# GpSimd waits across the per-trip block-diagonal, mask, state and new-conv copies, and the schedule of the cache pass-through copies on the ScalarE queue

A Trainium2 kernel in raw Bass, reviewed for correctness before it was run.

## The reference

~~~python
import math
import jax, jax.numpy as jnp
from jax import lax
import numpy as np
D_MODEL = 1024
BATCH = 1
SEQ = 512
DEPTH = 1
DEC_BATCH = 8
DEC_SEQ = 8
PAST_LEN = 2048
PAGE_SIZE = 128
D_MIX = D_MODEL
D_ATT = D_MIX // 2
D_CONV = D_MIX - D_ATT
HEAD_DIM = 64
N_HEADS = D_ATT // HEAD_DIM
CONV_WIDTH = 3
DILATED_PAIRS = ((128, 1), (512, 4), (2048, 16))
MAX_WINDOW = max(w for w, _ in DILATED_PAIRS)
Q_BLOCK = 128
LN_EPS = 1e-5
DEEPNORM_ALPHA = (2.0 * DEPTH) ** 0.25
DEEPNORM_BETA = (8.0 * DEPTH) ** -0.25
SPLIT_SIZES = (D_ATT, D_ATT, D_ATT, D_ATT, D_CONV, D_CONV, D_CONV, D_CONV)
D_IN = sum(SPLIT_SIZES)
kernel_name = "hymba_dilated_swa_shortconv_step"
def _dilated_branch(q, k_all, v_all, window, dilation, offset):
    b, t, h, dh = q.shape
    n_keys = window // dilation + 1
    qb = math.gcd(t, Q_BLOCK)
    n_blk = t // qb
    dist = dilation * jnp.arange(n_keys, dtype=jnp.int32)
    scale = dh ** -0.5
    def block(start):
        q_blk = lax.dynamic_slice_in_dim(q, start, qb, axis=1)
        q_idx = offset + start + jnp.arange(qb, dtype=jnp.int32)
        idx = q_idx[:, None] - dist[None, :]
        valid = idx >= 0
        idx = jnp.maximum(idx, 0)
        k_g = jnp.take(k_all, idx, axis=1)
        v_g = jnp.take(v_all, idx, axis=1)
        s = jnp.einsum('bqhd,bqjhd->bhqj', q_blk, k_g).astype(jnp.float32) * scale
        s = jnp.where(valid[None, None], s, -jnp.inf)
        lse = jax.nn.logsumexp(s, axis=-1)
        p = jnp.exp(s - lse[..., None]).astype(v_all.dtype)
        o = jnp.einsum('bhqj,bqjhd->bqhd', p, v_g)
        return o, lse
    o, lse = lax.map(block, jnp.arange(n_blk, dtype=jnp.int32) * qb)
    o = jnp.moveaxis(o, 0, 1).reshape(b, t, h, dh)
    lse = jnp.transpose(lse, (1, 0, 3, 2)).reshape(b, t, h)
    return o, lse
def _dilated_attention(q, k_all, v_all, offset):
    outs, lses = [], []
    for window, dilation in DILATED_PAIRS:
        o, lse = _dilated_branch(q, k_all, v_all, window, dilation, offset)
        outs.append(o)
        lses.append(lse)
    wts = jax.nn.softmax(jnp.stack(lses, axis=0), axis=0)
    return jnp.einsum('rbth,rbthd->bthd', wts.astype(q.dtype), jnp.stack(outs, axis=0))
def _layer_norm(x, g, b):
    xf = x.astype(jnp.float32)
    mu = jnp.mean(xf, axis=-1, keepdims=True)
    var = jnp.mean(jnp.square(xf - mu), axis=-1, keepdims=True)
    y = (xf - mu) * lax.rsqrt(var + LN_EPS) * g.astype(jnp.float32) + b.astype(jnp.float32)
    return y.astype(x.dtype)
def _hybrid_layer(x, k_past, v_past, conv_past, w_in, conv_w, w_out, ln_g, ln_b):
    bsz, t, _ = x.shape
    proj = jnp.einsum('btd,de->bte', x, w_in)
    q, k, v, g_att, gb, gc, hh, g_conv = jnp.split(
        proj, [int(s) for s in np.cumsum(SPLIT_SIZES)[:-1]], axis=-1)
    q = q.reshape(bsz, t, N_HEADS, HEAD_DIM)
    k = k.reshape(bsz, t, N_HEADS, HEAD_DIM)
    v = v.reshape(bsz, t, N_HEADS, HEAD_DIM)
    if k_past is None:
        k_all, v_all, offset = k, v, 0
    else:
        k_all = jnp.concatenate([k_past, k], axis=1)
        v_all = jnp.concatenate([v_past, v], axis=1)
        offset = k_past.shape[1]
    o_att = _dilated_attention(q, k_all, v_all, offset).reshape(bsz, t, D_ATT)
    att = o_att * jax.nn.silu(g_att)
    u = gc * hh
    u_pad = jnp.concatenate([conv_past.astype(u.dtype), u], axis=1)
    y_conv = conv_w[0] * u_pad[:, 0:t]
    for j in range(1, CONV_WIDTH):
        y_conv = y_conv + conv_w[j] * u_pad[:, j:j + t]
    z = gb * y_conv * jax.nn.silu(g_conv)
    mix = jnp.concatenate([att, z], axis=-1)
    out = jnp.einsum('bte,ed->btd', mix, w_out)
    y = _layer_norm(DEEPNORM_ALPHA * x + out, ln_g, ln_b)
    n_all = k_all.shape[1]
    keep = min(MAX_WINDOW, n_all)
    new_k = k_all[:, n_all - keep:]
    new_v = v_all[:, n_all - keep:]
    new_conv = u_pad[:, t:]
    return y, new_k, new_v, new_conv
def setup_inputs(seed: int = 0) -> dict:
    key = jax.random.key(seed)
    ks = jax.random.split(key, 10)
    win_buf = min(MAX_WINDOW, PAST_LEN)
    x_prompt = jax.random.normal(ks[0], (BATCH, SEQ, D_MODEL), jnp.float32)
    x_sample = jax.random.normal(ks[1], (DEC_BATCH, DEC_SEQ, D_MODEL), jnp.float32)
    cache_k = jax.random.normal(ks[2], (DEC_BATCH, win_buf, N_HEADS, HEAD_DIM), jnp.float32)
    cache_v = jax.random.normal(ks[3], (DEC_BATCH, win_buf, N_HEADS, HEAD_DIM), jnp.float32)
    state_conv = jax.random.normal(ks[4], (DEC_BATCH, CONV_WIDTH - 1, D_CONV), jnp.float32)
    w_in = jax.random.normal(ks[5], (D_MODEL, D_IN), jnp.float32) * D_MODEL ** -0.5
    conv_w = jax.random.normal(ks[6], (CONV_WIDTH, D_CONV), jnp.float32) * CONV_WIDTH ** -0.5
    w_out = jax.random.normal(ks[7], (D_MIX, D_MODEL), jnp.float32) * (D_MIX ** -0.5) * DEEPNORM_BETA
    ln_g = 1.0 + 0.1 * jax.random.normal(ks[8], (D_MODEL,), jnp.float32)
    ln_b = 0.01 * jax.random.normal(ks[9], (D_MODEL,), jnp.float32)
    return {"x_prompt": x_prompt, "x_sample": x_sample, "cache_k": cache_k,
            "cache_v": cache_v, "state_conv": state_conv, "w_in": w_in,
            "conv_w": conv_w, "w_out": w_out, "ln_g": ln_g, "ln_b": ln_b}
def reference(x_prompt, x_sample, cache_k, cache_v, state_conv, w_in, conv_w, w_out, ln_g, ln_b):
    y_prompt = x_prompt
    y_sample = x_sample
    conv0 = jnp.zeros((x_prompt.shape[0], CONV_WIDTH - 1, D_CONV), x_prompt.dtype)
    for _layer in range(DEPTH):
        y_prompt, new_k_prompt, new_v_prompt, new_conv_prompt = _hybrid_layer(
            y_prompt, None, None, conv0, w_in, conv_w, w_out, ln_g, ln_b)
        y_sample, new_k_sample, new_v_sample, new_conv_sample = _hybrid_layer(
            y_sample, cache_k, cache_v, state_conv, w_in, conv_w, w_out, ln_g, ln_b)
    return (y_prompt, y_sample, new_k_prompt, new_v_prompt, new_conv_prompt,
            new_k_sample, new_v_sample, new_conv_sample)
_drawn_inputs = setup_inputs
def setup_inputs(seed=0):
    import zlib
    import numpy as np
    out = dict(_drawn_inputs(seed))
    spreads = {}
    factors = {'ln_b': 5.739}
    for name, (base, spread) in spreads.items():
        noise = np.random.default_rng([zlib.crc32(name.encode()), seed]).standard_normal(out[name].shape)
        drawn = base * np.exp(spread * noise) if base else spread * noise
        out[name] = __import__('jax').numpy.asarray(drawn.astype(out[name].dtype))
    for name, factor in factors.items():
        out[name] = (out[name] * factor).astype(out[name].dtype)
    return out
~~~

## The kernel before

This version failed with a data race:

~~~text
RaceCondition: Serialization hazard (Pool instruction with Q7 core 0 reading SBUF partitions 64-79 then Pool instruction with Q7 core 4 reading SBUF partitions 64-79): the earlier instruction is Pool instruction #8 and engine Pool is only synchronized with Pool instructions through #6 when the current instruction issues; two Q7 cores both reading, or both writing, the same 16 SBUF partitions at the same time can corrupt data and hang the Pool engine (seen on trn2 hardware). Make the Pool engine wait for the earlier instruction's completion before it issues the current one.
Earlier instruction:
I-284 :  PL TensorCopy out=[dt.float32@q_bd_set+32776:[[512, 64], [144, 4], [64, 2], [1, 8]]] in=[dt.float32@qk_set+295424:[[4608, 64], [576, 4], [1, 16]]]  update:S[qbd_done]++1
Current instruction:
I-285 :  PL TensorCopy out=[dt.float32@mask_s_set+1280:[[1344, 128], [1, 64]]] in=[dt.float32@mask_new_set:[[256, 128], [1, 64]]]  update:S[masked_new]++1
~~~

Parts that the change does not touch are left out, as marked.

~~~python
from contextlib import ExitStack
import numpy as np
import concourse.bass as bass
from concourse import mybir
P = 128
D_MODEL = 1024
SEQ = 512
DEC_BATCH = 8
DEC_SEQ = 8
PAST_LEN = 2048
N_HEADS = 8
HEAD_DIM = 64
D_ATT = N_HEADS * HEAD_DIM
CONV_WIDTH = 3
PAIRS = ((128, 1), (512, 4), (2048, 16))
LN_EPS = 1e-5
ALPHA = 2.0 ** 0.25
SCALE = HEAD_DIM ** -0.5
NS = DEC_BATCH * DEC_SEQ
NT = SEQ + NS
HALF = NT // 2
HP_LEFT = SEQ - HALF
KT = D_MODEL // P
NHP = D_ATT // P
NPAIR = DEC_BATCH // 2
QKV_TILES = 3 * NHP
ROUND_TILES = 5
W_TILES = QKV_TILES + NPAIR * ROUND_TILES
USED_TILES = 10
USED = USED_TILES * P
REST = PAST_LEN - USED
REST_ROWS = DEC_BATCH * REST * D_ATT // (256 * 1024)
S_COLS = USED + NS
K_PIECES = 4
K_COLS = USED // K_PIECES
K_SLOT = NHP * 2 * K_COLS
V_PIECES = 10
V_SLOTS = 6
QT = SEQ // P
X_CHUNKS = ((0, 1), (1, 3), (3, 5), (5, 7), (7, 8))
PAD_COLS = 2 + SEQ + DEC_BATCH * (2 + DEC_SEQ)
NEG = -1e30
BIG = 3e38
F32 = mybir.dt.float32
F32R = mybir.dt.float32r
ALU = mybir.AluOpType
ACT = mybir.ActivationFunctionType
AX_X = mybir.AxisListType.X
MIX_ORDER = (4, 5, 6, 7, 0, 1, 2, 3)
MIX_SPLITS = [(NHP, 2 * NHP, 0, P), (0, NHP, 0, P)] + [(0, 2 * NHP, t * P, (t + 1) * P) for t in range(1, QT)] \
# ... lines 51 to 53 left out
def layer_step(nc, d):
    with ExitStack() as ctx:
        def sb(name, shape, dt=F32, stack=ctx):
            return stack.enter_context(nc.sbuf_tensor(name, shape, dt))
        def bank(name):
            return ctx.enter_context(nc.psum_tensor(name, [P, 512], F32))
        def sem(name):
            return ctx.enter_context(nc.semaphore(name))
# ... lines 62 to 121 left out
        vt_done, vt_read, vn_read = sem("vt_done"), sem("vt_read"), sem("vn_read")
        zeroed, qbd_done, masked_new, padded = sem("zeroed"), sem("qbd_done"), sem("masked_new"), sem("padded")
        u_done, y_step, y_done, z_done, new_conv_done = (
            sem("u_done"), sem("y_step"), sem("y_done"), sem("z_done"), sem("new_conv_done"))
        k_used, v_used = sem("k_used"), sem("v_used")
        pr_scores, pr_masked, pr_exp, pr_inv, pr_norm = (
# ... lines 128 to 130 left out
            sem("s_masked"), sem("s_max"), sem("s_exp"), sem("s_inv"), sem("s_norm"))
        s_turned, s_moved, s_pv, s_out = sem("s_turned"), sem("s_moved"), sem("s_pv"), sem("s_out")
        so_turned, so_moved, s_mixed = sem("so_turned"), sem("so_moved"), sem("s_mixed")
        g_exp, g_step = sem("g_exp"), sem("g_step")
        m_hi_done, m_lo_done, wo_hi_done, wo_lo_done = (
            sem("m_hi_done"), sem("m_lo_done"), sem("wo_hi_done"), sem("wo_lo_done"))
        o_done, r_done, ln_step, ln_sqrt, ln_scaled, ln_done = (
            sem("o_done"), sem("r_done"), sem("ln_step"), sem("ln_sqrt"), sem("ln_scaled"), sem("ln_done"))
        x_raw = k_buf[:, 0:KT * NT]
        v_stage = [gcs, zb]
        u_s = u_pad[:, 2 + SEQ:].rearrange("p (b t) -> p b t", t=2 + DEC_SEQ)
        y_s = y_pad[:, 2 + SEQ:].rearrange("p (b t) -> p b t", t=2 + DEC_SEQ)
        negmax_pr, sum_pr, inv_pr = stat[:, 0:2], stat[:, 2:4], stat[:, 4:6]
        negmax_p, negmax_s, sum_s, inv_s = stat[:, 6:10], stat[:, 10:11], stat[:, 11:12], stat[:, 28:29]
        bn, mv, rstd = stat[:, 12:24], stat[:, 24:26], stat[:, 26:27]
        std = stat[:, 27:28]
        def tile0(i):
            return QKV_TILES + ROUND_TILES * i
        def width(u):
            return (QT - u) * P
        def out_banks(t):
            return (px[0], px[1]) if t % 2 == 0 else (pt[1], po)
        def qbd_copy_ap(e):
            a = q_bd[e * 64:e * 64 + 64, e * 8:e * 8 + 8]
            return bass.AP(tensor=a.tensor, offset=a.offset, ap=[[NHP * P, 64], [P + 16, NHP], [64, 2], [1, 8]])
        def diagonal_ap(e):
            a = pt[0][e * 64:e * 64 + 64, e * 8:e * 8 + 8]
            return bass.AP(tensor=a.tensor, offset=a.offset, ap=[[512, 64], [P + 16, NHP], [64, 2], [1, 8]])
        block = ctx.enter_context(nc.Block())
        @block.sync
        def _(sp):
            def load_w(tile):
                slot = tile % 2
                if tile >= 2:
                    sp.wait_ge(w_lo_done, tile - 1)
                sp.dma_start(w_raw[:, slot * 1024:(slot + 1) * 1024],
                             d["w_tiles"][tile * P:(tile + 1) * P, :]).then_inc(w_in[slot], 16)
            def load_k(i, c):
                n = K_PIECES * i + c
                if n >= 2:
                    sp.wait_ge(k_used, n - 1)
                sp.dma_start(k_buf[:, n % 2 * K_SLOT:(n % 2 + 1) * K_SLOT],
                             d["k_used"][n * P:(n + 1) * P, :]).then_inc(k_in[n % 2], 16)
            def load_v(i, n):
                n += V_PIECES * i
                slot = n % V_SLOTS
                if n >= V_SLOTS:
                    sp.wait_ge(v_used, n - V_SLOTS + 1)
                sp.dma_start(v_buf[:, slot * 1024:(slot + 1) * 1024],
                             d["v_used"][n * P:(n + 1) * P, :]).then_inc(v_in[slot], 16)
            load_w(0)
            for n, (k0, k1) in enumerate(X_CHUNKS):
                c = slice(k0 * NT, k1 * NT)
                sp.dma_start(x_raw[:, c], d["xT"][:, c]).then_inc(x_in[n], 16)
            load_w(1)
            for tensor, name in ((ident, "ident"), (mask_pr, "mask_pr"), (mask_new, "mask_new"), (state, "state"),
                                 (conv_w, "conv_w")):
                sp.dma_start(tensor[:, :], d[name]).then_inc(small_in, 16)
            sp.dma_start(mask_s[:, 0:USED], d["mask_s"]).then_inc(small_in, 16)
            for tile in range(2, QKV_TILES):
                load_w(tile)
                if tile == 3:
                    sp.wait_ge(x_lo_done, len(X_CHUNKS))
                    load_k(0, 0)
                if tile == 5:
                    load_k(0, 1)
                if tile >= 6:
                    load_v(0, tile - 6)
            load_w(QKV_TILES)
            load_w(QKV_TILES + 1)
            sp.wait_ge(pj_read[0], 2 * NHP)
            sp.wait_ge(pj_read[1], 2 * NHP)
            sp.dma_start(d["kT_new"], qk[:, NHP * NT:]).then_inc(kv_out, 16)
            sp.wait_ge(vt_read, NHP)
            sp.dma_start(d["v_prompt"].rearrange("(t p) n -> p t n", p=P),
                         v_rows[:, :].rearrange("p (t n) -> p t n", t=QT)).then_inc(kv_out, 16)
            sp.wait_ge(vn_read, NHP)
            sp.dma_start(d["v_sample"], v_new[:, :]).then_inc(kv_out, 16)
            for i in range(NPAIR):
                t0 = tile0(i)
                last = i == NPAIR - 1
                load_w(t0 + 2)
                load_w(t0 + 3)
                load_k(i, 2)
                load_k(i, 3)
                load_w(t0 + 4)
                if not last:
                    load_k(i + 1, 0)
                    load_w(t0 + 5)
                    load_k(i + 1, 1)
                    load_w(t0 + 6)
                    for n in range(6, 10):
                        load_v(i, n)
                    for n in range(0, 6):
                        load_v(i + 1, n)
            sp.wait_ge(kv_out, 48)
            sp.wait_ge(k_used, K_PIECES * NPAIR)
            sp.wait_ge(s_masked, K_PIECES * NPAIR)
            sp.wait_ge(pr_pv, QT * NPAIR)
            v_before = {3: (6, 7), 5: (8, 9)}
            for n in range(KT):
                for v in v_before.get(n, ()):
                    load_v(NPAIR - 1, v)
                sp.dma_start(wo_raw[:, n * 2048 + 1024:(n + 1) * 2048],
                             d["w_out"][n * P:(n + 1) * P, :]).then_inc(wo_in[n], 16)
            sp.wait_ge(s_pv, NPAIR)
            sp.dma_start(y_t[0:1, :], d["ln_gb"]).then_inc(ln_in, 16)
            sp.wait_ge(new_conv_done, 2 * NPAIR)
            sp.dma_start(d["new_conv"], new_conv[:, :]).then_inc(conv_out, 16)
            for t in range(QT + 1):
                rows = P if t < QT else NS
                if t >= 2:
                    sp.wait_ge(r_done, 2 * (t - 1))
                sp.dma_start(x_res[0:rows, t % 2 * 1024:(t % 2 + 1) * 1024],
                             d["x_rows"][t * P:t * P + rows, :]).then_inc(res_in[t % 2], 16)
                if t >= 1:
                    sp.wait_ge(ln_done, t)
                    sp.dma_start(d["y"][(t - 1) * P:t * P, :],
                                 y_t[:, (t - 1) % 2 * 1024:((t - 1) % 2 + 1) * 1024]).then_inc(y_out[(t - 1) % 2], 16)
            sp.wait_ge(ln_done, QT + 1)
            sp.dma_start(d["y"][SEQ:NT, :], y_t[0:NS, QT % 2 * 1024:(QT % 2 + 1) * 1024]).then_inc(y_out[QT % 2], 16)
            sp.wait_ge(y_out[0], 16 * 3)
            sp.wait_ge(y_out[1], 16 * 2)
            sp.wait_ge(conv_out, 16)
            sp.wait_ge(copied, 16 * (2 * REST_ROWS + NPAIR * (K_PIECES + V_PIECES // 2)))
        @block.gpsimd
        def _(pool):
            pool.memset(q_bd[:, :], 0.0).then_inc(zeroed, 1)
            pool.memset(u_pad[:, 0:2], 0.0).then_inc(zeroed, 1)
            pool.wait_ge(zeroed, 2)
            pool.wait_ge(small_in, 96)
            for h in range(2):
                pool.wait_ge(pj_read[h], 2 * NHP)
            for i in range(NPAIR):
                if i:
                    pool.wait_ge(k_used, K_PIECES * i)
                for e in range(2):
                    src = qk[e * 64:e * 64 + 64, 0:NHP * NT].rearrange("p (h t) -> p h t", t=NT)[
                        :, :, SEQ + 16 * i:SEQ + 16 * i + 16].rearrange("p h (b q) -> p h b q", b=2)
                    pool.tensor_copy(qbd_copy_ap(e), src).then_inc(qbd_done, 1)
                if i:
                    pool.wait_ge(s_masked, K_PIECES * i)
                pool.tensor_copy(mask_s[:, USED:], mask_new[:, i * NS:(i + 1) * NS]).then_inc(masked_new, 1)
                if i:
                    pool.wait_ge(y_done, i)
                pool.tensor_copy(u_s[:, :, 0:2], state[:, i * 2 * DEC_BATCH:(i + 1) * 2 * DEC_BATCH]
                                 .rearrange("p (b t) -> p b t", t=2)).then_inc(padded, 1)
                pool.wait_ge(u_done, i + 1)
                pool.wait_ge(pj_read[1], tile0(i) + 2)
                pool.tensor_copy(new_conv[:, i * 18:i * 18 + 2], u_pad[:, SEQ:SEQ + 2]).then_inc(new_conv_done, 1)
                pool.tensor_copy(new_conv[:, i * 18 + 2:i * 18 + 18].rearrange("p (b t) -> p b t", t=2),
                                 u_s[:, :, DEC_SEQ:DEC_SEQ + 2]).then_inc(new_conv_done, 1)
            pool.wait_ge(ln_in, 16)
            pool.partition_broadcast(ln_g[:, :], y_t[0:1, 0:D_MODEL]).then_inc(ln_spread, 1)
            pool.partition_broadcast(ln_b[:, :], y_t[0:1, D_MODEL:]).then_inc(ln_spread, 1)
        @block.scalar
        def _(act):
            def split_hi(tile):
                slot = tile % 2
                act.wait_ge(w_in[slot], 16 * (tile // 2 + 1))
                if tile >= 2:
                    act.wait_ge(pj_done[1], tile - 1)
                c = slice(slot * 1024, (slot + 1) * 1024)
                nc.scalar.copy(w_hi[:, c], w_raw[:, c]).then_inc(w_hi_done, 1)
            split_hi(0)
            for n, (k0, k1) in enumerate(X_CHUNKS):
                c = slice(k0 * NT, k1 * NT)
                act.wait_ge(x_in[n], 16)
                nc.scalar.copy(x_hi[:, c], x_raw[:, c]).then_inc(x_hi_done, 1)
            split_hi(1)
            def copy_rest(n):
                name = ("k_rest", "v_rest")[n % 2]
                rows = slice(n // 2 * 256, (n // 2 + 1) * 256)
                act.dma_start(d[name + "_out"][rows, :], d[name][rows, :]).then_inc(copied, 16)
            def copy_k(i, c):
                rows = slice((K_PIECES * i + c) * P, (K_PIECES * i + c + 1) * P)
                act.dma_start(d["k_used_out"][rows, :], d["k_used"][rows, :]).then_inc(copied, 16)
            def copy_v(i, s):
                rows = slice((V_PIECES * i + 2 * s) * P, (V_PIECES * i + 2 * s + 2) * P)
                act.dma_start(d["v_used_out"][rows, :], d["v_used"][rows, :]).then_inc(copied, 16)
            copy_rest(0)
            copy_rest(1)
            for tile in range(2 * NHP):
                act.wait_ge(pj_done[0], tile + 1)
                nc.scalar.copy(qk[:, tile * NT:tile * NT + HALF], pj[0][:, 0:HALF]).then_inc(pj_read[0], 1)
                split_hi(tile + 2)
                copy_rest(tile + 2)
            for f in range(NHP):
                tile = 2 * NHP + f
                act.wait_ge(pj_done[0], tile + 1)
                if f >= 2:
                    act.wait_ge(vt_done, f - 1)
                nc.scalar.copy(v_stage[f % 2][:, 0:HALF], pj[0][:, 0:HALF]).then_inc(pj_read[0], 1)
                split_hi(tile + 2)
                copy_rest(tile + 2)
                if f >= 1:
                    act.wait_ge(vt_done, f)
                    nc.scalar.copy(v_rows[:, :].rearrange("p (t n) -> p t n", t=QT)[:, :, (f - 1) * P:f * P],
                                   pt[0][:, :].rearrange("p (t n) -> p t n", t=QT)).then_inc(vt_read, 1)
            act.wait_ge(vt_done, NHP)
            nc.scalar.copy(v_rows[:, :].rearrange("p (t n) -> p t n", t=QT)[:, :, (NHP - 1) * P:],
                           pt[0][:, :].rearrange("p (t n) -> p t n", t=QT)).then_inc(vt_read, 1)
            def exp_prompt(i, u):
                for e in range(2):
                    act.wait_ge(pr_masked, 2 * (QT * i + u) + e + 1)
                    p = p_pr[:, e * SEQ:e * SEQ + width(u)]
                    nc.scalar.activation(p, p, ACT.Exp, bias=negmax_pr[:, e:e + 1], scale=-1.0,
                                         accum_out=sum_pr[:, e:e + 1]).then_inc(pr_exp, 1)
            def move_prompt(i, u):
                for e in range(2):
                    act.wait_ge(pr_turned, 2 * (QT * i + u) + e + 1)
                    nc.scalar.copy(pt_pr[:, e * SEQ:e * SEQ + width(u)], pt[e][:, 0:width(u)]).then_inc(pr_moved, 1)
            def copy_c(i, h):
                act.wait_ge(pj_done[h], tile0(i) + 1)
                nc.scalar.copy(gcs[:, h * HALF:(h + 1) * HALF], pj[h][:, 0:HALF]).then_inc(pj_read[h], 1)
            def exp_gate(i, tile, h):
                act.wait_ge(pj_done[h], tile0(i) + tile + 1)
                c = slice(h * HALF, (h + 1) * HALF)
                nc.scalar.activation(rg[:, c], pj[h][:, 0:HALF], ACT.Exp, scale=-1.0).then_inc(g_exp, 1)
            def exp_sample(i):
                act.wait_ge(s_max, i + 1)
                nc.scalar.activation(p_s[:, :], p_s[:, :], ACT.Exp, bias=negmax_s, scale=-1.0,
                                     accum_out=sum_s).then_inc(s_exp, 1)
            def move_sample(i, g):
                act.wait_ge(s_turned, 3 * i + g + 1)
                if g < 2:
                    nc.scalar.copy(pt_s[:, g * 512:(g + 1) * 512], pt[g][:, :]).then_inc(s_moved, 1)
                else:
                    nc.scalar.copy(pt_s[:, 1024:1280], pt[0][:, 0:256]).then_inc(s_moved, 1)
                    nc.scalar.copy(pt_s[0:NS, 1280:1408], pt[0][0:NS, 256:384]).then_inc(s_moved, 1)
            def out_prompt(i):
                act.wait_ge(pr_pv, QT * (i + 1))
                if i:
                    act.wait_ge(pj_read[1], tile0(i))
                nc.scalar.copy(o_pr[:, :], po[:, :]).then_inc(pr_out, 1)
            def out_sample(i):
                act.wait_ge(s_pv, i + 1)
                nc.scalar.copy(o_s[:, :], sc[:, :]).then_inc(s_out, 1)
            def out_sample_turned(i):
                act.wait_ge(so_turned, i + 1)
                for e in range(2):
                    dst = att_s[e * 64:e * 64 + 64, :].rearrange("p (h t) -> p h t", t=NS)[
                        :, :, 16 * i:16 * i + 16].rearrange("p h (b q) -> p h b q", b=2)
                    nc.scalar.copy(dst, diagonal_ap(e)).then_inc(so_moved, 1)
            def split_wo(n):
                act.wait_ge(wo_in[n], 16)
                nc.scalar.copy(wo[:, n * 2048:n * 2048 + 1024], wo_raw[:, n * 2048 + 1024:(n + 1) * 2048])\
                    .then_inc(wo_hi_done, 1)
            def split_mix(n):
                k0, k1, c0, c1 = MIX_SPLITS[n]
                act.wait_ge(pj_done[1], W_TILES)
                if c0 == SEQ:
                    act.wait_ge(s_mixed, 1)
                else:
                    act.wait_ge(pj_read[0], W_TILES - (k0 == NHP))
                    if c1 > HALF:
                        act.wait_ge(pj_read[1], W_TILES)
                nc.scalar.copy(token_cols(x_hi, k0, k1, c0, c1), token_cols(mix, k0, k1, c0, c1)).then_inc(m_hi_done, 1)
            def act_round(i):
                t0 = tile0(i)
                last = i == NPAIR - 1
                if i == 0:
                    exp_prompt(0, 0)
                copy_c(i, 0)
                copy_k(i, 0)
                copy_v(i, 0)
                move_prompt(i, 0)
                exp_prompt(i, 1)
                copy_c(i, 1)
                move_prompt(i, 1)
                split_hi(t0 + 2)
                copy_k(i, 1)
                copy_v(i, 1)
                exp_prompt(i, 2)
                move_prompt(i, 2)
                copy_k(i, 2)
                exp_prompt(i, 3)
                exp_sample(i)
                move_prompt(i, 3)
                split_hi(t0 + 3)
                copy_v(i, 2)
                out_prompt(i)
                move_sample(i, 0)
                move_sample(i, 1)
                split_hi(t0 + 4)
                move_sample(i, 2)
                if last:
                    split_wo(0)
                    split_wo(1)
                exp_gate(i, 3, 0)
                copy_k(i, 3)
                if last:
                    split_wo(2)
                    split_wo(3)
                exp_gate(i, 3, 1)
                if not last:
                    split_hi(t0 + 5)
                    out_sample(i)
                    exp_gate(i, 4, 0)
                    copy_v(i, 3)
                    out_sample_turned(i)
                    exp_prompt(i + 1, 0)
                    exp_gate(i, 4, 1)
                    split_hi(t0 + 6)
                else:
                    split_wo(4)
                    exp_gate(i, 4, 0)
                    split_wo(5)
                    split_wo(6)
                    exp_gate(i, 4, 1)
                    split_mix(0)
                    out_sample(i)
                    split_mix(1)
                    split_wo(7)
                    out_sample_turned(i)
            for i in range(NPAIR):
                act_round(i)
            def copy_late(n):
                if n < 2 * (REST_ROWS - 7):
                    copy_rest(2 * 7 + n)
                elif n < 2 * (REST_ROWS - 7) + NPAIR:
                    copy_v(n - 2 * (REST_ROWS - 7), 4)
                else:
                    copy_v(NPAIR - 1, 3)
            for n in range(2, len(MIX_SPLITS)):
                split_mix(n)
                copy_late(2 * n - 4)
                copy_late(2 * n - 3)
            for t in range(QT + 1):
                rows = P if t < QT else NS
                act.wait_ge(ln_step, 5 * t + 4)
                nc.scalar.activation(std[0:rows, :], rstd[0:rows, :], ACT.Sqrt).then_inc(ln_sqrt, 1)
                if t < 3:
                    copy_late(8 + 2 * t)
                    copy_late(9 + 2 * t)
        @block.vector
        def _(dve):
            def split_lo(tile):
                c = slice(tile % 2 * 1024, (tile % 2 + 1) * 1024)
                dve.wait_ge(w_hi_done, tile + 1)
                nc.vector.tensor_tensor(w_lo[:, c], w_raw[:, c], w_hi[:, c].bitcast(F32), ALU.subtract)\
                    .then_inc(w_lo_done, 1)
            split_lo(0)
            for n, (k0, k1) in enumerate(X_CHUNKS):
                c = slice(k0 * NT, k1 * NT)
                dve.wait_ge(x_hi_done, n + 1)
                nc.vector.tensor_tensor(x_lo[:, c], x_raw[:, c], x_hi[:, c].bitcast(F32), ALU.subtract)\
                    .then_inc(x_lo_done, 1)
            split_lo(1)
            for tile in range(2 * NHP):
                dve.wait_ge(pj_done[1], tile + 1)
                nc.vector.tensor_copy(qk[:, tile * NT + HALF:(tile + 1) * NT], pj[1][:, 0:HALF]).then_inc(pj_read[1], 1)
                split_lo(tile + 2)
            for f in range(NHP):
                tile = 2 * NHP + f
                dve.wait_ge(pj_done[1], tile + 1)
                if f >= 2:
                    dve.wait_ge(vt_done, f - 1)
                nc.vector.tensor_copy(v_stage[f % 2][:, HALF:], pj[1][:, 0:HALF]).then_inc(pj_read[1], 1)
                split_lo(tile + 2)
                if f >= 1:
                    dve.wait_ge(vt_done, f)
                    nc.vector.tensor_copy(v_new[:, (f - 1) * P:f * P], po[0:NS, 0:P]).then_inc(vn_read, 1)
            dve.wait_ge(vt_done, NHP)
            nc.vector.tensor_copy(v_new[:, (NHP - 1) * P:], po[0:NS, 0:P]).then_inc(vn_read, 1)
            dve.wait_ge(small_in, 96)
            def mask_prompt(i, u):
                dve.wait_ge(pr_scores, QT * i + u + 1)
                w = width(u)
                for e in range(2):
                    nc.vector.tensor_tensor_reduce(
                        out=p_pr[:, e * SEQ:e * SEQ + w], in0=px[e][:, 0:w], in1=mask_pr[:, SEQ - w:],
                        scale=-SCALE, scalar=BIG, op0=ALU.add, op1=ALU.min,
                        accum_out=negmax_pr[:, e:e + 1]).then_inc(pr_masked, 1)
            def norm_prompt(i, u):
                n = QT * i + u
                dve.wait_ge(pr_exp, 2 * n + 2)
                nc.vector.reciprocal(inv_pr, sum_pr).then_inc(pr_inv, 1)
                dve.wait_ge(pr_inv, n + 1)
                for e in range(2):
                    p = p_pr[:, e * SEQ:e * SEQ + width(u)]
                    nc.vector.tensor_scalar(p, p, inv_pr[:, e:e + 1], None, ALU.mult).then_inc(pr_norm, 1)
            def mask_sample(i, c):
                if c == 0:
                    if i:
                        dve.wait_ge(s_turned, 3 * i)
                    dve.wait_ge(masked_new, i + 1)
                dve.wait_ge(k_used, K_PIECES * i + c + 1)
                c0 = c * K_COLS
                w = K_COLS + (NS if c == K_PIECES - 1 else 0)
                nc.vector.tensor_tensor_reduce(
                    out=p_s[:, c0:c0 + w], in0=sc[:, 0:w], in1=mask_s[:, c0:c0 + w],
                    scale=-SCALE, scalar=BIG, op0=ALU.add, op1=ALU.min,
                    accum_out=negmax_p[:, c:c + 1]).then_inc(s_masked, 1)
            def gate_half(i, tile, h):
                c = slice(h * HALF, (h + 1) * HALF)
                n = 2 * (tile - 3) + h
                dve.wait_ge(g_exp, 4 * i + n + 1)
                step = 12 * i + 3 * n
                nc.vector.tensor_scalar(rg[:, c], rg[:, c], 1.0, None, ALU.add).then_inc(g_step, 1)
                dve.wait_ge(g_step, step + 1)
                nc.vector.reciprocal(rg[:, c], rg[:, c]).then_inc(g_step, 1)
                dve.wait_ge(g_step, step + 2)
                if tile == 3:
                    nc.vector.tensor_tensor(rg[:, c], rg[:, c], zb[:, c], ALU.mult).then_inc(g_step, 1)
                else:
                    dve.wait_ge(pr_out, i + 1)
                    e = slice(h * HALF, min((h + 1) * HALF, SEQ))
                    nc.vector.tensor_tensor(rg[:, e], rg[:, e], o_pr[:, e], ALU.mult).then_inc(g_step, 1)
                dve.wait_ge(g_step, step + 3)
                row = (NHP if tile == 3 else 0) + i
                nc.vector.tensor_tensor(mix[:, row * NT + h * HALF:row * NT + (h + 1) * HALF], pj[h][:, 0:HALF],
                                        rg[:, c], ALU.mult).then_inc(pj_read[h], 1)
            def conv_taps(i, tap):
                n = PAD_COLS - 2
                cw = conv_w[:, i * CONV_WIDTH + tap:i * CONV_WIDTH + tap + 1]
                if tap == 0:
                    dve.wait_ge(u_done, i + 1)
                    dve.wait_ge(pj_read[0], tile0(i) + 2)
                    dve.wait_ge(pj_read[1], tile0(i) + 2)
                    dve.wait_ge(padded, i + 1)
                    nc.vector.tensor_scalar(y_pad[:, 0:n], u_pad[:, 0:n], cw, None, ALU.mult).then_inc(y_step, 1)
                else:
                    dve.wait_ge(y_step, 2 * i + tap)
                    nc.vector.scalar_tensor_tensor(y_pad[:, 0:n], u_pad[:, tap:n + tap], cw, y_pad[:, 0:n],
                                                   ALU.mult, ALU.add).then_inc((y_step, y_done)[tap - 1], 1)
            def split_wo_lo(n):
                dve.wait_ge(wo_hi_done, n + 1)
                lo = slice(n * 2048 + 1024, (n + 1) * 2048)
                nc.vector.tensor_tensor(wo[:, lo], wo_raw[:, lo], wo[:, n * 2048:n * 2048 + 1024].bitcast(F32),
                                        ALU.subtract).then_inc(wo_lo_done, 1)
            def split_mix_lo(n):
                k0, k1, c0, c1 = MIX_SPLITS[n]
                dve.wait_ge(m_hi_done, n + 1)
                nc.vector.tensor_tensor(token_cols(x_lo, k0, k1, c0, c1), token_cols(mix, k0, k1, c0, c1),
                                        token_cols(x_hi, k0, k1, c0, c1).bitcast(F32), ALU.subtract)\
                    .then_inc(m_lo_done, 1)
            def dve_round(i):
                t0 = tile0(i)
                last = i == NPAIR - 1
                if i == 0:
                    mask_prompt(0, 0)
                norm_prompt(i, 0)
                mask_sample(i, 0)
                mask_prompt(i, 1)
                norm_prompt(i, 1)
                mask_sample(i, 1)
                split_lo(t0 + 2)
                mask_prompt(i, 2)
                norm_prompt(i, 2)
                mask_sample(i, 2)
                dve.wait_ge(pj_done[0], t0 + 2)
                if i:
                    dve.wait_ge(new_conv_done, 2 * i)
                nc.vector.tensor_tensor(u_pad[:, 2:2 + HALF], pj[0][:, 0:HALF], gcs[:, 0:HALF], ALU.mult)\
                    .then_inc(pj_read[0], 1)
                mask_prompt(i, 3)
                norm_prompt(i, 3)
                mask_sample(i, 3)
                dve.wait_ge(s_masked, K_PIECES * (i + 1))
                nc.vector.tensor_reduce(negmax_s, negmax_p, AX_X, ALU.min).then_inc(s_max, 1)
                dve.wait_ge(pj_done[1], t0 + 2)
                nc.vector.tensor_tensor(u_pad[:, 2 + HALF:2 + SEQ], pj[1][:, 0:HP_LEFT], gcs[:, HALF:SEQ], ALU.mult)\
                    .then_inc(u_done, 1)
# ... lines 595 to 626 left out
                if not last:
# ... lines 628 to 631 left out
                    split_lo(t0 + 6)
                else:
                    split_wo_lo(4)
                    gate_half(i, 4, 0)
# ... lines 636 to 652 left out
            for t in range(QT + 1):
                rows = P if t < QT else NS
                banks = out_banks(t)
                y = y_t[0:rows, t % 2 * 1024:(t % 2 + 1) * 1024]
# ... lines 657 to 682 left out
        def _(pe):
# ... lines 684 to 697 left out
            def turn_v(f):
                for h in range(2):
                    pe.wait_ge(pj_read[h], 2 * NHP + f + 1)
                if f == 0:
                    pe.wait_ge(small_in, 96)
                else:
                    pe.wait_ge(vt_read, f)
                    pe.wait_ge(vn_read, f)
# ... lines 706 to 722 left out
            def prompt_scores(i, u):
                n = QT * i + u
                t = QT - 1 - u
                if n == 0:
                    for h in range(2):
                        pe.wait_ge(pj_read[h], 2 * NHP)
                else:
                    pe.wait_ge(pr_masked, 2 * n)
                for k in range(t + 1):
# ... lines 732 to 737 left out
            def prompt_turn(i, u):
                n = QT * i + u
                for e in range(2):
                    pe.wait_ge(pr_norm, 2 * n + e + 1)
                    if u:
                        pe.wait_ge(pr_moved, 2 * n + e - 1)
                    elif i == 0:
                        pe.wait_ge(vt_read, NHP)
                    elif e == 0:
                        pe.wait_ge(so_moved, 2 * i)
                    else:
                        pe.wait_ge(s_moved, 4 * i)
                    for k in range(QT - u):
# ... lines 751 to 753 left out
            def prompt_values(i, u):
# ... lines 755 to 757 left out
                if u == 0:
                    if i:
                        pe.wait_ge(pr_out, i)
                    else:
                        pe.wait_ge(vn_read, NHP)
                for k in range(t + 1):
# ... lines 764 to 769 left out
            def sample_scores(i, c):
                n = K_PIECES * i + c
                pe.wait_ge(k_in[n % 2], 16 * (n // 2 + 1))
                if c == 0:
                    pe.wait_ge(qbd_done, 2 * (i + 1))
                    if i:
                        pe.wait_ge(s_out, i)
# ... lines 777 to 793 left out
            def sample_turn(i, g):
                if g == 0:
                    pe.wait_ge(s_norm, i + 1)
                if g < 2:
                    pe.wait_ge(pr_moved, 2 * QT * (i + 1))
                else:
                    pe.wait_ge(s_moved, 4 * i + 1)
                bank_ = pt[g % 2]
# ... lines 802 to 806 left out
            def sample_values(i, s):
                pe.wait_ge(s_moved, 4 * i + (s // 2 + 1 if s < V_PIECES // 2 - 1 else 4))
                if s == 0:
                    pe.wait_ge(s_masked, K_PIECES * (i + 1))
# ... lines 811 to 835 left out
            def pe_round(i):
# ... lines 837 to 863 left out
                if not last:
# ... lines 865 to 868 left out
                    project(t0 + 4, 1)
                else:
                    project(t0 + 4, 0)
                    project(t0 + 4, 1)
# ... lines 873 to 875 left out
            for t in range(QT + 1):
                rows = P if t < QT else NS
                banks = out_banks(t)
                if t == 0:
                    pe.wait_ge(pr_masked, 2 * QT * NPAIR)
                elif t == 1:
                    pe.wait_ge(s_moved, 4 * NPAIR)
                    pe.wait_ge(pr_out, NPAIR)
                else:
                    pe.wait_ge(r_done, 2 * (t - 1))
                parts = ((0, 0, NHP), (1, 0, NHP), (0, NHP, KT), (1, NHP, KT)) if t == 0 else ((0, 0, KT), (1, 0, KT))
                for part, (h, n0, n1) in enumerate(parts):
                    out = banks[h][0:rows, :]
                    if t == 0:
                        pe.wait_ge(m_lo_done, 1 + part // 2)
                    else:
                        pe.wait_ge(m_lo_done, t + 2)
                    for n in range(n0, n1):
# ... lines 894 to 941 left out
def kernel(x_prompt, x_sample, cache_k, cache_v, state_conv, w_in, conv_w, w_out, ln_g, ln_b):
# ... lines 943 to 956 left out
    a["v_used"] = v_used.reshape(NPAIR, 2, 5, 2, P, D_ATT).transpose(0, 2, 1, 4, 3, 5).reshape(NPAIR * 10 * P, 1024)
    a["k_rest"], a["v_rest"] = (r.reshape(REST_ROWS * 256, 1024) for r in (k_rest, v_rest))
    a["state"] = np.asarray(state_conv).reshape(DEC_BATCH, 2, NHP, P).transpose(3, 2, 0, 1).reshape(P, -1)
    a["conv_w"] = np.asarray(conv_w).reshape(CONV_WIDTH, NHP, P).transpose(2, 1, 0).reshape(P, -1)
# ... lines 961 to 970 left out
    d = {n: nc.dram_tensor("in_" + n, v.shape, F32, kind="ExternalInput").ap() for n, v in a.items()}
    d.update({n: nc.dram_tensor("out_" + n, s, F32, kind="ExternalOutput").ap() for n, s in outs.items()})
# ... lines 973 to 994 left out
~~~

## The change

The GpSimd stream prepares, in each trip, the block-diagonal queries, the mask tail for the new tokens, the carried conv state and the new conv state. Each of those copies is now followed by a wait on its own completion semaphore, so that no Pool instruction starts while another Q7 core may still be touching the same 16 partitions. The last round's fourth V pass-through copy is issued inside `act_round`, and `copy_late` keeps the remaining rest copies and the fifth V copy of each pair.

~~~diff
--- before.py
+++ after.py
@@ -267,20 +267,25 @@
                 for e in range(2):
                     src = qk[e * 64:e * 64 + 64, 0:NHP * NT].rearrange("p (h t) -> p h t", t=NT)[
                         :, :, SEQ + 16 * i:SEQ + 16 * i + 16].rearrange("p h (b q) -> p h b q", b=2)
                     pool.tensor_copy(qbd_copy_ap(e), src).then_inc(qbd_done, 1)
+                    pool.wait_ge(qbd_done, 2 * i + e + 1)
                 if i:
                     pool.wait_ge(s_masked, K_PIECES * i)
                 pool.tensor_copy(mask_s[:, USED:], mask_new[:, i * NS:(i + 1) * NS]).then_inc(masked_new, 1)
+                pool.wait_ge(masked_new, i + 1)
                 if i:
                     pool.wait_ge(y_done, i)
                 pool.tensor_copy(u_s[:, :, 0:2], state[:, i * 2 * DEC_BATCH:(i + 1) * 2 * DEC_BATCH]
                                  .rearrange("p (b t) -> p b t", t=2)).then_inc(padded, 1)
+                pool.wait_ge(padded, i + 1)
                 pool.wait_ge(u_done, i + 1)
                 pool.wait_ge(pj_read[1], tile0(i) + 2)
                 pool.tensor_copy(new_conv[:, i * 18:i * 18 + 2], u_pad[:, SEQ:SEQ + 2]).then_inc(new_conv_done, 1)
+                pool.wait_ge(new_conv_done, 2 * i + 1)
                 pool.tensor_copy(new_conv[:, i * 18 + 2:i * 18 + 18].rearrange("p (b t) -> p b t", t=2),
                                  u_s[:, :, DEC_SEQ:DEC_SEQ + 2]).then_inc(new_conv_done, 1)
+                pool.wait_ge(new_conv_done, 2 * i + 2)
             pool.wait_ge(ln_in, 16)
             pool.partition_broadcast(ln_g[:, :], y_t[0:1, 0:D_MODEL]).then_inc(ln_spread, 1)
             pool.partition_broadcast(ln_b[:, :], y_t[0:1, D_MODEL:]).then_inc(ln_spread, 1)
         @block.scalar
@@ -434,8 +439,9 @@
                     split_hi(t0 + 6)
                 else:
                     split_wo(4)
                     exp_gate(i, 4, 0)
+                    copy_v(i, 3)
                     split_wo(5)
                     split_wo(6)
                     exp_gate(i, 4, 1)
                     split_mix(0)
@@ -447,12 +453,10 @@
                 act_round(i)
             def copy_late(n):
                 if n < 2 * (REST_ROWS - 7):
                     copy_rest(2 * 7 + n)
-                elif n < 2 * (REST_ROWS - 7) + NPAIR:
+                else:
                     copy_v(n - 2 * (REST_ROWS - 7), 4)
-                else:
-                    copy_v(NPAIR - 1, 3)
             for n in range(2, len(MIX_SPLITS)):
                 split_mix(n)
                 copy_late(2 * n - 4)
                 copy_late(2 * n - 3)
~~~

## The check

The check is the build for the chip, then a run in the instruction-level simulator with its race detector on. The run must end, and the outputs must be finite and agree with the reference within bounds. The ways it can end:

A. it passes
B. a data race: two accesses to the same memory (SBUF, PSUM or DRAM) that nothing orders, a PSUM bank conflict among them
C. a semaphore race: a wait that different increments can meet, or an increment or clear that is not ordered with a wait and can change what the wait sees
D. deadlock or hang: instructions wait on each other for ever, whether the build finds the cycle, the simulator stops, or the run times out
E. NaN or inf turns up in an output or on the way
F. wrong values: finite, but they differ from the reference by more than the check allows
G. a read of memory that was never written or still holds another tile's data, or an access out of bounds
H. the build refuses the kernel: no space, an operand or instruction that the hardware rules do not allow, or a check of the builder such as low-precision accumulation
I. the chip stops the program with an error

## The review, before the run

**Pool against Pool.** The reported pair was the `e == 1` copy, where core 0 reads partitions 64-79, followed by the 128-partition `mask_s` copy, where core 4 reads the same partitions. `pool.wait_ge(qbd_done, 2 * i + e + 1)` now separates them.
- The other four copies in a trip end in a wait on their own semaphore: `masked_new` i+1, `padded` i+1, `new_conv_done` 2i+1 and 2i+2. The next trip's shifted copy therefore finds nothing in flight.
- The two opening memsets are closed by `zeroed` 2.

**Semaphore counts.** Over four trips `qbd_done` reaches 8, `masked_new` 4, `padded` 4 and `new_conv_done` 8.
- Only Pool increments these four, and each new wait equals the count after the instruction just issued. No other increment can meet the wait, and none waits on another engine, so no cycle is added.
- The older consumers still fit: PE waits `qbd_done` 2(i+1), DVE waits `masked_new` i+1 and `new_conv_done` 2i, and SP waits `new_conv_done` 8.

**Pool against other engines.**
- `q_bd` is rewritten after `k_used` 4i, and the `mask_s` tail after `s_masked` 4i.
- The state columns are rewritten after `y_done` i. `y_done` rises once per round, on tap 2.
- The `new_conv` copies wait for `u_done` and for `pj_read[1]` at `tile0(i) + 2`.
- `small_in` receives six DMAs, so 96 is the full count.
- The largest `q_bd` column is 8 + 432 + 64 + 7 = 511, inside 512.

**Pass-through copies.** `REST_ROWS` is 8·768·512/262144 = 12, so there are 24 rest copies. ACT issues 0 to 13 before the rounds.
- The use of `m_lo_done` up to `t + 2 = 6` indicates that `MIX_SPLITS` has six entries. The late calls then run n = 0..7 in the mix loop and 8..13 in the norm loop.
- n = 0..9 gives rest 14..23, and n = 10..13 gives `copy_v(0..3, 4)`.
- The old branch for `copy_v(NPAIR - 1, 3)` needed n = 14, which is never called. It would have left `copied` 16 short. The last round now issues that copy itself.
- The total is 24 + 4·(4 + 5) = 60 DMAs, which matches SP's final wait of 16·60. Each row block is written once, from DRAM inputs, and only the total is awaited.

**Last round.** The added `copy_v(i, 3)` has no wait in front and touches no on-chip memory. It cannot block `split_wo(5)` beyond issue time. `split_wo(3)` and `split_wo(5)` depend on late V loads behind `v_used`, but those need only earlier `sample_values` calls, whose `move_sample` inputs ACT has already issued.

**Buffers reused in flight.**
- `x_raw` in `k_buf` is released by `x_lo_done` 5. `w_raw`, `k_buf` and `v_buf` slots each have one DMA in flight per semaphore.
- `pt[0]`, `pt[1]`, `po`, `sc` and `px` are released by `so_moved`, `s_moved`, `pr_out`, `s_out` and `pr_masked` with counts that match their increments.
- `y_out` expects 48 and 32, for three and two stores.

**Least trust.** Apart from the two opening memsets, the two `partition_broadcast` calls are the only back-to-back Pool instructions left without a wait between them. Both read partition 0 and write all 128 partitions from start partition 0. Under the Trainium skill's "GPSIMD Engine Reference", core k serves the same 16 partitions of each, so the same core meets the same partitions twice. The destinations differ, and the second does not read what the first wrote. This fails only if the operation is modelled with several cores reading the source row.

The other open risk is code not shown: the aliasing of `ln_g`, `ln_b`, `x_res` and `wo_raw`, the PE order of `prompt_turn` against the next `prompt_scores`, and the norm loop. The previous run stopped at the first Pool trip, so its result says nothing about those.

**Numerics.** The change alters no arithmetic. Masking, min-accumulate and `Exp` with `scale=-1.0` agree in sign.

Chances: A 0.64, B 0.15, C 0.03, D 0.07, E 0.02, F 0.05, G 0.02, H 0.01, I 0.01.

Forecast: A.

## The result

The version passed the check. It also gave the right result on a Trainium2 chip.

## Why

**The reported pair.** The earlier run named a copy over 64 partitions and the 128-partition copy after it. The offset `q_bd_set+32776` is 64·512 + 8, so the first is the `e == 1` copy. The source offset 295424 is 64·4608 + 512, where 512 is `SEQ` with i = 0, so it belongs to the first trip.

The message gives partitions 64-79 to Q7 core 0 in the first copy and to core 4 in the second. Cores are thus counted from each instruction's start partition. `pool.wait_ge(qbd_done, 2 * i + e + 1)` now stands between the two. Only Pool increments `qbd_done`, so for `e == 1` the count 2i+2 can be reached only when both copies of the trip are complete.

**The seam between trips.** The second `new_conv` copy covers 128 partitions and ends a trip. The next trip's shifted copy reads partitions 64-127 with its own core 0 on 64-79, the same shape of conflict in reverse order. `pool.wait_ge(new_conv_done, 2 * i + 2)` closes it. The earlier run stopped before it could reach this seam, so whether that code would have been reported there was not run.

**Waits that may be spare.** The earlier run did not object to the `e == 0` copy followed by the `e == 1` copy; they use the same cores on disjoint partitions. The `mask_s`, state and `new_conv` copies all start at partition 0, so one core meets the same partitions in each. By the message's rule the waits between those look unneeded. Leaving them out was not run. The two `partition_broadcast` calls have no wait between them and passed.

**Exact counts.** Each new wait names the total after the instruction just issued. At `e == 1`, one less would be met by the `e == 0` copy alone, let the shifted copy still be in flight, and restore the reported hazard. One more would make Pool wait for an increment of a later copy in its own queue, which could never issue.

**No cycle with other engines.** In each trip Pool issues the mask copy before it waits for `u_done` i+1. DVE waits for `masked_new` i+1 before the multiply that gives `u_done` i+1. The new waits depend on Pool alone and leave that order as it was.

**The pass-through total.** `REST_ROWS` is 12, so there are 24 rest copies, 16 K copies and 20 V copies: 60 in all. SP ends on `sp.wait_ge(copied, 16 * (2 * REST_ROWS + NPAIR * (K_PIECES + V_PIECES // 2)))`, which is 960.

The `m_lo_done` waits reach 6, so six mix splits give late calls n = 0..7, and the norm loop gives 8..13. Those cover rest 14..23 and `copy_v(0..3, 4)`. The old branch for `copy_v(NPAIR - 1, 3)` needed n = 14. By the shown code the earlier version would have issued 59 copies, reached 944, and left SP waiting. That was not run, because the race came first. Now `copy_v(i, 3)` sits in the last round and the count is exactly 60.

**What is not settled.** The aliasing of several buffers and most of the PE stream are in lines left out. The pass found no fault in them, but does not show which line secures them.

## On a chip

The simulator pass leaves open whether its model of Pool ordering matches the silicon; the Trainium skill's "GPSIMD Engine Reference" says that consecutive Pool instructions are no barrier between Q7 cores and that stale reads were measured on trn2. The right result on one Trainium2 chip agrees with the pass, but a single good result does not prove that a timing-dependent fault is absent.

## The review in hindsight

The forecast was right. The deciding steps were the two counts: "each new wait equals the count after the instruction just issued", which rules out both a remaining overlap among the loop's copies and a self-wait, and "The total is 24 + 4·(4 + 5) = 60 DMAs, which matches SP's final wait of 16·60".

The second count also found that the old `copy_v(NPAIR - 1, 3)` branch was never reached. The failure report said nothing about that, since the earlier run stopped at the race.

The place given least trust, the two `partition_broadcast` calls, was judged by start partition and core, and the run bears that out. The review used the same rule for the reported pair and named the shifted copy at the seam between trips. Applied to every copy in the loop, it would also have shown that the waits between copies starting at partition 0 probably do not matter.

## What to carry to other kernels

Check the seam from the last instruction of one loop trip to the first ones of the next as well. When work is handed out by a running index, list every index that is called and compare the total with the final wait; a reported race can hide a missing increment further on.
